# A change to a kernel

A Trainium2 kernel in raw Bass. Each change is traced through the code before it is run; then its result is given, and at the end why.

## The inputs

From the reference program:

~~~python
D_MODEL = 1024
BATCH = 1
SEQ = 256
DEPTH = 1
CTX_LEN = 256
GRID_W = 64
POOL_WINDOWS = (2, 4, 8, 16)
POOL_GROUPS = len(POOL_WINDOWS)
POOL_GROUP_DIM = 128
POOL_WIDTH = POOL_GROUPS * POOL_GROUP_DIM
GLA_HEADS = 4
GLA_DK = D_MODEL // 2
GLA_DV = D_MODEL
GLA_HK = GLA_DK // GLA_HEADS
GLA_HV = GLA_DV // GLA_HEADS
GLA_GATE_RANK = 16
GLA_GATE_NORMALIZER = 16.0
GLA_CHUNK = 64
N_BRANCHES = 2
IN_WIDTHS = (POOL_WIDTH, GLA_DK, GLA_DK, GLA_DV, GLA_DV, N_BRANCHES * D_MODEL, 2 * GLA_GATE_RANK)
IN_SPLITS = tuple(int(s) for s in np.cumsum(IN_WIDTHS)[:-1])
D_IN = int(sum(IN_WIDTHS))
N_GROUPS = 4
EXPERTS_PER_GROUP = 8
N_EXPERTS = N_GROUPS * EXPERTS_PER_GROUP
TOP_K_IN_GROUP = 2
D_EXPERT = D_MODEL // 2
MOD_CHUNKS = 6
EPS = 1e-6
DEPTH_2 = 2
HEAD_DIM = 64
N_MIXERS = 2
MOBA_HEADS = 16
MOBA_BLOCK = 256
MOBA_TOPK = 3
MOBA_Q_CHUNK = 32
DIL_GROUPS = ((128, 1), (512, 4), (2048, 16))
DIL_HEADS_PER_GROUP = 4
DIL_HEADS = DIL_HEADS_PER_GROUP * len(DIL_GROUPS)
def setup_inputs(seed=0):
    out = dict(first_inputs(seed))
    for name, value in second_inputs(seed + 1).items():
        if name != "x":
            out[name + "_2"] = value
    return out
def setup_inputs(seed=0):
    import zlib
    import numpy as np
    out = dict(_drawn_inputs(seed))
    spreads = {}
    factors = {'c_ctx': 3.33,
     'norm1_g': 3.456,
     'gla_a2_f': 3.613,
     'gla_a2_b': 3.747,
     'gla_onorm_g': 6.762,
     'pool_scale': 3.187,
     'router_grp_b': 64.0,
     'router_exp_b': 64.0,
     'norm2_g': 8.0}
    for name, (base, spread) in spreads.items():
        noise = np.random.default_rng([zlib.crc32(name.encode()), seed]).standard_normal(out[name].shape)
        drawn = base * np.exp(spread * noise) if base else spread * noise
        out[name] = jnp.asarray(drawn.astype(out[name].dtype))
    for name, factor in factors.items():
        out[name] = (out[name] * factor).astype(out[name].dtype)
    return out
~~~

## The kernel

This version passes the check below. Parts that the changes do not touch are left out, as marked.

~~~python
import numpy as np
import concourse.bass as bass
from concourse import mybir
from contextlib import ExitStack
P = 128
D = 1024
KT = D // P
T = 256
TT = T // P
CH = 64
NCH = T // CH
NH = 4
HV = 256
DK = NH * P
RANK = 16
# ... lines 16 to 19 left out
FF = 4096
# ... lines 21 to 31 left out
def constants():
# ... lines 33 to 43 left out
    for g, w in enumerate(WINDOWS):
        lo = np.clip(t % CH - w // 2, 0, CH)
        hi = np.clip(t % CH + w // 2, 0, CH)
# ... lines 47 to 56 left out
    at, cols, n = {}, [], 0
    for name, a in parts.items():
        a = np.asarray(a, np.float32)
        at[name] = (n, a.shape[1])
# ... lines 61 to 72 left out
CONST_AT, _ = constants()
# ... lines 74 to 88 left out
TURN = [("x", 0, "A"), ("x", 1, "V")]
for _j in range(EXPERTS_PER_TURN):
    TURN += [("up", _j, "V")] + [("w", 0, "A"), ("w", 1, "V")] * (_j == 0) + [("down", _j, "V")]
TURN_AT = {(kind, j): n for n, (kind, j, _) in enumerate(TURN)}
MODS = (0, 2, 1, 3)
# ... lines 94 to 103 stand in the diff
    for l in range(2):
        for i in range(len(PRODUCTS[l])):
            key = product_half(l, i)[:2]
            order += [key] * (key not in order)
        order += [(f"proj{l}", s) for s in range(2)]
        order += [(f"{kind}{l}", s) for s in range(FF // 512) for kind in ("ff_in", "ff_out")]
    return {key: n for n, key in enumerate(order)}
def bank_plan():
    order = [("vectors", 0, "V")]
# ... lines 113 to 136 left out
    for tt in range(TT):
        order += [("hT", 2 * tt, "A"), ("hT", 2 * tt + 1, "A"), ("router", tt, "A")]
    order += [("logits", 0, "V")]
    order += [("rank", 0, "V"), ("count", 0, "V")]
    order += [("moe", (turn, kind, j), o) for turn in range(TURNS) for kind, j, o in TURN]
# ... lines 142 to 148 stand in the diff
SLAB_AT = slab_plan()
_ORDER = bank_plan()
SLABS = list(SLAB_AT)
# ... lines 152 to 170 left out
NFF = FF // 256
PRE = [("w_in", s, u) for s in (2, 3, 1, 4, 0) for u in range(2)]
HALVES = [("w_in", s, u) for s in range(5, 11) for u in range(2)]
# ... lines 174 to 182 left out
HALF_AT = {key: n for n, key in enumerate(HALVES)}
WB, FB = 2, 3
# ... lines 185 to 196 left out
BANK_AT = {(name, i): n for n, (name, i, _) in enumerate(_ORDER)}
OWNER = [o for _, _, o in _ORDER]
def build(nc, a, out):
# ... lines 200 to 206 left out
    with ctx:
# ... lines 208 to 217 left out
        K1 = 1024
# ... lines 219 to 223 left out
        def at(o, *dims):
            n = int(np.prod(dims))
            assert o + n <= ARENA
            names = " ".join(f"x{i}" for i in range(len(dims)))
            v = arena[:, o:o + n] if o + n <= LOW else above[:, o - LOW:o - LOW + n]
            if len(dims) == 1:
                return v
            return v.rearrange(f"p ({names}) -> p {names}", **{f"x{i}": d for i, d in enumerate(dims)})
# ... lines 232 to 238 left out
        x_mod = at(32 * K1, KT, T)
# ... lines 240 to 285 left out
        dcol = at(17 * K1, TT, P)
        dcomb = at(17 * K1 + 256, T)
        def split_at(name, o, *dims):
# ... lines 289 to 296 stand in the diff
        w3lo = split_at("w3lo", 34 * K1, SLAB // 2)
        hres = at(20 * K1, TT, D)
        rsum_ = at(22 * K1, TT, D)
# ... lines 300 to 306 left out
        by_sin = at(35 * K1 + 512, 2, T)
        att = at(34 * K1, 3, TT, GROUP * HD)
        vt = at(36 * K1, 2, TT, GROUP * HD)
# ... lines 310 to 316 stand in the diff
        hidlo = split_at("hidlo", 45 * K1 + 512, HB, 2, T)
        hhi = split_at("hhi", 20 * K1, KT, T)
        hlo = split_at("hlo", 18 * K1, KT, T)
        chi = split_at("chi", 42 * K1, KT, T)
        clo = split_at("clo", 22 * K1, KT, T)
# ... lines 322 to 339 left out
        mod = sb("mod", [P, 2 * KT, 2])
# ... lines 341 to 381 left out
        bank_full = sem("bank_full")
        freed = {"V": sem("bank_freed_by_vector"), "A": sem("bank_freed_by_scalar")}
# ... lines 384 to 394 left out
        d_hT = sem("dense_tokens_ready")
        d_full = sem("dense_bank_full")
        d_act = sem("dense_scalar_done")
# ... lines 398 to 404 stand in the diff
        def freed_by(g):
            return freed[OWNER[g]], sum(o == OWNER[g] for o in OWNER[:g + 1])
        def moved(eng, name, i):
            eng.wait_ge(*freed_by(BANK_AT[name, i]))
        m0 = BANK_AT["moe", (0, "x", 0)]
# ... lines 410 to 415 left out
        def turn_moved(eng, it, kind, j, back=0):
# ... lines 417 to 420 left out
            eng.wait_ge(freed[o], it * per + before)
        def finished(h):
            name, s, u = HALVES[h]
            if h in SUMMED:
                return summed, SUMMED.index(h) + 1
            if h < MIXER_HALVES:
                mixer_use = {"gla_br": ("ygla", 2 * s + u), "w_in": ("g", 2 * (s - 5) + u) if s < 7 else ("gate", 2 * (s - 7) + u)}
                return bank_full, BANK_AT[mixer_use[name]] + 1
# ... lines 429 to 436 stand in the diff
            k, w = src.shape[1], src.shape[2]
            raw = view(SLAB_AT[name, s], k, w)
            if h in SUMMED:
# ... lines 440 to 450 left out
            hi, lo = (t[:, 0:k * w].rearrange("p (k n) -> p k n", k=k) for t in pair)
# ... lines 452 to 489 left out
        def product_bank(i):
            return acc[:, 0, 512 * (i % 2):512 * (i % 2) + 512]
# ... lines 492 to 510 left out
        def w_in(s):
# ... lines 512 to 536 left out
        def _(sp):
# ... lines 538 to 563 left out
            for (name, s), n in SLAB_AT.items():
# ... lines 565 to 619 left out
                elif s == looped:
                    def loads_of_turn(it):
                        for j in range(looped, looped + per):
                            what, before = slab_freed(moe0 + j - ring_)
# ... lines 624 to 647 left out
        def _(act):
# ... lines 649 to 653 left out
            def take(name, i):
                act.wait_ge(bank_full, BANK_AT[name, i] + 1)
                return bank_of(name, i)
# ... lines 657 to 672 left out
            def split_hi(h):
                if h >= len(HALVES):
                    return
                name, s, _ = HALVES[h]
                n = SLAB_AT[name, s]
                act.wait_ge(landed[SLOT_OF[n]], 16 * NTH[n])
                if PRIOR[h] is not None:
                    act.wait_ge(*finished(PRIOR[h]))
                raw, hi, _ = half_of(h)
                if rotates(h):
                    act.activation(in_half(hi, 0), of_half(raw, 0), ACT.Copy)
                    act.activation(in_half(hi, 1), of_half(raw, 1), ACT.Copy).then_inc(G["whi_ready"], 1)
                else:
                    act.activation(hi, raw, ACT.Copy).then_inc(G["whi_ready"], 1)
            def pre_hi(i):
                raw, hi, _ = pre_half(i)
                n = SLAB_AT[PRE[i][:2]]
                act.wait_ge(landed[SLOT_OF[n]], 16 * NTH[n])
                if i >= 2:
                    act.wait_ge(*pre_finished(i - 2))
                act.activation(hi, raw, ACT.Copy).then_inc(G["prehi_ready"], 1)
# ... lines 694 to 697 left out
            for n, (src, name) in enumerate(((ctok, "ctx"), (xtok, "x"))):
# ... lines 699 to 702 left out
                act.wait_ge(G["square_ready"], TT * n + TT)
                pair = slice(TT * n, TT * n + TT)
                act.activation(nstd[:, pair], nss[:, pair], ACT.Sqrt, bias=oeps[:, 0:1], scale=1.0 / D).then_inc(G["nstd_ready"], 1)
            for i in range(4):
                tt, q = divmod(i, 2)
                b = take("c_tiles", i).rearrange("p (k t) -> p k t", k=4)
                act.activation(cT[:, 4 * q:4 * q + 4, tt * P:(tt + 1) * P], b, ACT.Copy).then_inc(freed["A"], 1)
            def c_affine(q):
                act.wait_ge(G["mod_ready"], q + 1)
                for kt in range(4 * q, 4 * q + 4):
                    act.activation(c_mod[:, kt, :], cT[:, kt, :], ACT.Identity, bias=mod[:, kt, 1:2], scale=scale1[:, 1, kt:kt + 1]).then_inc(G["c_ready"], 1)
            def x_hi(q):
                v = slice(4 * q, 4 * q + 4)
                act.wait_ge(G["h_ready"], 4 * q + 4)
                act.activation(hhi[:, v, :], x_mod[:, v, :], ACT.Copy).then_inc(G["hhi_ready"], 1)
            def c_hi(q):
                v = slice(4 * q, 4 * q + 4)
                act.wait_ge(G["c_ready"], 4 * q + 4)
                act.activation(chi[:, v, :], c_mod[:, v, :], ACT.Copy).then_inc(G["chi_ready"], 1)
            moved(act, "c_tiles", 3)
# ... lines 723 to 729 stand in the diff
            mod_rows(1)
            mod_rows(3)
            c_affine(1)
            x_hi(1)
            c_hi(1)
            b = take("lr", 0)
            act.wait_ge(G["lr_ones"], 1)
            for j in (2, 3):
                p_ = slice(32 * j, 32 * j + RANK)
                act.activation(lrT[p_, :], b[p_, 0:T], ACT.Copy).then_inc(G["lr_part"], 1)
            for tt in range(TT):
                for j in range(4):
                    act.activation(ez[j // 2][:, 2 * (j % 2) + tt, :], take("z", (tt, j)), ACT.Abs).then_inc(G["abs_ready"], 1)
                if tt == 0:
                    pre_hi(2)
# ... lines 745 to 750 stand in the diff
            def value_tokens(i):
# ... lines 752 to 758 stand in the diff
            for i in range(4):
                d, hp = divmod(i, 2)
                b = take("cum", i).rearrange("p (h t) -> p h t", h=2)
                act.activation(dec[:, 0, d, 2 * hp:2 * hp + 2, :], b, ACT.Exp)
                ins = act.activation(dec[:, 1, d, 2 * hp:2 * hp + 2, :], b, ACT.Exp, scale=-1.0)
                ins.then_inc(freed["A"], 1)
            for i in range(4):
                d, tt = divmod(i, 2)
                act.activation(remc[:, d, tt, :], take("remc", i), ACT.Exp).then_inc(freed["A"], 1)
            act.wait_ge(G["L_ready"], 4)
# ... lines 769 to 784 left out
            def state(h):
                if h >= 2:
                    act.wait_ge(bank_full, BANK_AT["o", h - 2] + 1)
                act.activation(S0[:, h % 2, :, :], take("s0", h).rearrange("p (d v) -> p d v", d=2), ACT.Copy).then_inc(freed["A"], 1)
            state(0)
            for h in range(NH):
# ... lines 791 to 794 left out
                ins.then_inc(freed["A"], 1)
# ... lines 796 to 800 left out
            act.activation(orstd[:, :, :], oss[:, :, :], ACT.Sqrt, bias=oeps[:, 0:1], scale=1.0 / HV).then_inc(G["ostd_ready"], 1)
            split_hi(0)
            act.activation(utok[:, 0, :], take("u", 0), ACT.Copy).then_inc(freed["A"], 1)
            split_hi(1)
# ... lines 805 to 813 stand in the diff
                ins = act.activation(gates[:, 2 * i:2 * i + 2, :], b.rearrange("p (k t) -> p k t", k=2), ACT.Sigmoid)
                ins.then_inc(freed["A"], 1)
                if i == 1:
                    moved(act, "oT", 3)
                    act.activation(ghi, gT, ACT.Copy).then_inc(G["ghi_ready"], 1)
            for i in range(4):
                split_hi(12 + i + WB)
                act.wait_ge(G["z_ready"], i + 1)
                v = slice(2 * i, 2 * i + 2)
                act.activation(zhi[:, v, :], sq[:, v, :], ACT.Copy).then_inc(G["zhi_ready"], 1)
            for h in range(16 + WB, MIXER_HALVES):
                split_hi(h)
            def token_std(n, tt, src, dst, eps, bias=0.0):
                act.activation(dst, src, ACT.Square, bias=bias, accum_out=lss[:, tt:tt + 1]).then_inc(G["ssq_ready"], 1)
                act.wait_ge(G["ssq_ready"], TT * n + tt + 1)
                act.activation(lstd[:, tt:tt + 1], lss[:, tt:tt + 1], ACT.Sqrt, bias=oeps[:, eps:eps + 1], scale=1.0 / D).then_inc(G["lstd_ready"], 1)
# ... lines 830 to 876 left out
            for g in range(4):
                p_ = slice(32 * g, 32 * g + 32)
# ... lines 879 to 921 left out
            for l in range(2):
                h0 = HALF_AT[f"qkv{l}", 0, 0]
# ... lines 924 to 980 left out
                else:
# ... lines 982 to 998 left out
                    act.wait_ge(G["share_diff"], 1)
                    act.activation(share[:, :, 0:DIL_H], share[:, :, 0:DIL_H], ACT.Exp).then_inc(G["share_exp"], 1)
# ... lines 1001 to 1011 left out
                split_hi(hf)
                for tt in range(TT):
                    layer_std(2 * l + 1, tt)
                    x_high(2 * l + 1, 2 * tt)
                    x_high(2 * l + 1, 2 * tt + 1)
# ... lines 1017 to 1026 stand in the diff
                if l == 0:
                    split_hi(HALF_AT["qkv1", 0, 0])
                for tt in range(TT):
                    layer_std(2 * l + 2, tt)
# ... lines 1031 to 1036 left out
        def _(dve):
# ... lines 1038 to 1042 left out
            def take(name, i):
                dve.wait_ge(bank_full, BANK_AT[name, i] + 1)
                return bank_of(name, i)
# ... lines 1046 to 1048 left out
            def split_lo(h):
                if h >= len(HALVES):
                    return
                raw, hi, lo = half_of(h)
                dve.wait_ge(G["whi_ready"], h + 1)
                if rotates(h):
                    dve.tensor_tensor(in_half(lo, 0), of_half(raw, 0), in_half(hi.bitcast(F32), 0), ALU.subtract)
                    dve.tensor_tensor(in_half(lo, 1), of_half(raw, 1), in_half(hi.bitcast(F32), 1), ALU.subtract).then_inc(G["split_ready"], 1)
                else:
                    dve.tensor_tensor(lo, raw, hi.bitcast(F32), ALU.subtract).then_inc(G["split_ready"], 1)
            def pre_lo(i):
                raw, hi, lo = pre_half(i)
                dve.wait_ge(G["prehi_ready"], i + 1)
                dve.tensor_tensor(lo, raw, hi.bitcast(F32), ALU.subtract).then_inc(G["prelo_ready"], 1)
# ... lines 1063 to 1072 left out
            dve.tensor_copy(cols[:, :], b[:, 0:NVEC]).then_inc(freed["V"], 1)
# ... lines 1074 to 1084 left out
                dve.tensor_tensor(dst, b, dst, ALU.add).then_inc(freed["V"], 1)
# ... lines 1086 to 1090 left out
                    dve.tensor_scalar(src[:, tt, :], src[:, tt, :], nstd[:, TT * n + tt:TT * n + tt + 1], None, ALU.mult).then_inc(G["tn_ready"], 1)
# ... lines 1092 to 1094 left out
                dve.tensor_copy(xT[:, 4 * q:4 * q + 4, tt * P:(tt + 1) * P], b).then_inc(freed["V"], 1)
            def x_lo(q):
                v = slice(4 * q, 4 * q + 4)
                dve.wait_ge(G["hhi_ready"], q + 1)
                dve.tensor_tensor(hlo[:, v, :], x_mod[:, v, :], hhi[:, v, :].bitcast(F32), ALU.subtract).then_inc(G["hlo_ready"], 1)
            def c_lo(q):
                v = slice(4 * q, 4 * q + 4)
                dve.wait_ge(G["chi_ready"], q + 1)
                dve.tensor_tensor(clo[:, v, :], c_mod[:, v, :], chi[:, v, :].bitcast(F32), ALU.subtract).then_inc(G["clo_ready"], 1)
            for q in range(2):
# ... lines 1105 to 1108 left out
                for r in range(2):
                    ins = dve.scalar_tensor_tensor(scale1[:, r, v], mod[:, KT + 4 * q:KT + 4 * q + 4, r], 1.0, col("norm1_g", 4 * q, 4), ALU.add, ALU.mult)
                ins.then_inc(G["mod_ready"], 1)
                moved(dve, "x_tiles", 3)
                dve.wait_ge(G["mod_ready"], q + 1)
                for kt in range(4 * q, 4 * q + 4):
# ... lines 1115 to 1122 stand in the diff
            b = take("lr", 0)
            for j in range(2):
                p_ = slice(32 * j, 32 * j + RANK)
                if j == 1:
                    dve.wait_ge(G["lr_part"], 2)
                ins = dve.tensor_copy(lrT[p_, :], b[p_, 0:T])
            ins.then_inc(freed["V"], 1)
            for tt in range(TT):
                for j in range(4):
                    dve.wait_ge(G["abs_ready"], 4 * tt + j + 1)
                    dve.tensor_scalar(L[:, 2 * j + tt, :], take("z", (tt, j)), 0.0, None, ALU.min).then_inc(freed["V"], 1)
                if tt == 0:
                    pre_lo(2)
# ... lines 1136 to 1148 stand in the diff
            for d in range(2):
                o = CH - 1 if d == 0 else 0
                dve.tensor_copy(decay[:, d, :, :], dec[:, 0, d, :, :].rearrange("p h (n t) -> p h n t", n=NCH)[:, :, :, o])
                link(dve.tensor_tensor(dec[:, 1, d, :, :], dec[:, 1, d, :, :], kT, ALU.mult))
            moved(dve, "remc", 3)
            for i in range(2):
                dve.wait_ge(G["kc_done"], i + 1)
# ... lines 1156 to 1161 left out
            for i in range(2):
# ... lines 1163 to 1166 left out
                ins.then_inc(freed["V"], 1)
# ... lines 1168 to 1186 left out
                dve.tensor_tensor(dst, src, f.unsqueeze(3).to_broadcast([P, NH, f.shape[2], CH]), ALU.mult).then_inc(G["keys_ready"], 1)
# ... lines 1188 to 1194 left out
                dve.tensor_copy(full_[:, :, end, :], queries[:, :, end, :]).then_inc(G["keys_ready"], 1)
# ... lines 1196 to 1203 left out
            for h in range(NH):
                if h >= 2:
                    dve.wait_ge(bank_full, BANK_AT["o", h - 2] + 1)
                for d in range(2):
# ... lines 1208 to 1212 left out
                    dve.tensor_copy(cross[:, h % 2, d, far], b[:, d, far]).then_inc(freed["V"], 1)
                dve.wait_ge(v_step, n_step[0])
                for k in range(2):
                    dve.tensor_tensor(cross[:, h % 2, k, P * k:P * k + P], diagonal[:, 0, k, :], diagonal[:, 1, k, :], ALU.add).then_inc(G["cross_ready"], 1)
                dve.wait_ge(G["cross_ready"], 2 * h + 2)
# ... lines 1218 to 1220 left out
            dve.wait_ge(G["ostd_ready"], 1)
            link(dve.reciprocal(orstd[:, :, :], orstd[:, :, :]))
            for tt in range(TT):
                v = otok[:, tt, :].rearrange("p (h v) -> p h v", h=NH)
                dve.tensor_tensor(v, v, orstd[:, tt, :].unsqueeze(2).to_broadcast([P, NH, HV]), ALU.mult).then_inc(G["on_ready"], 1)
            split_lo(0)
            split_lo(1)
# ... lines 1228 to 1248 stand in the diff
                if s == 7:
                    dve.wait_ge(G["ghi_ready"], 1)
                    dve.tensor_tensor(glo, gT, ghi.bitcast(F32), ALU.subtract).then_inc(G["glo_ready"], 1)
            dve.wait_ge(bc2_in, 16)
            moved(dve, "mod_bc", 9)
            link(dve.scalar_tensor_tensor(bc_gain2, bc_gain2, 1.0, bc_n2, ALU.add, ALU.mult))
            moved(dve, "gate", 7)
            for i in range(4):
                b = take("ypool", i).rearrange("p (k t) -> p k t", k=2)
                ins = dve.tensor_tensor(sq[:, 2 * i:2 * i + 2, :], b, gates[:, 2 * i:2 * i + 2, :], ALU.mult)
                ins.then_inc(freed["V"], 1)
            def z_low(i):
                dve.wait_ge(G["zhi_ready"], i + 1)
                v = slice(2 * i, 2 * i + 2)
# ... lines 1263 to 1278 stand in the diff
                dve.wait_ge(G["lstd_ready"], TT * n + tt + 1)
                link(dve.reciprocal(lrstd[:, tt:tt + 1], lstd[:, tt:tt + 1]))
            def summed_tile(n, tt):
                if tt == 0:
                    dve.wait_ge(acc_full, n + 1)
                else:
                    last = ("w_o", 1, 1) if n == 0 else HALVES[HALF_AT[f"ff_in{n // 2}", 0, 0] - 1] if n % 2 else (f"ff_out{n // 2 - 1}", FF // 512 - 1, 1)
                    dve.wait_ge(*finished(HALF_AT[last]))
# ... lines 1287 to 1289 left out
            def residual_of_mixer(tt, q):
                f = half[q]
                link(dve.tensor_tensor(tmp[:, tt, f], acc[:, tt, f], bc_g1[:, f], ALU.mult))
                dve.tensor_tensor(xres[:, tt, f], tmp[:, tt, f], xres[:, tt, f], ALU.add).then_inc(G["x1_ready"], 1)
            def gained(tt, q, n):
                dve.wait_ge(G["x1_ready"], n)
# ... lines 1296 to 1299 left out
                    dve.scalar_tensor_tensor(h2tok[:, tt, f], tmp[:, tt, f], lrstd[:, tt:tt + 1], bc_sh2[:, f], ALU.mult, ALU.add).then_inc(G["ht_ready"], 1)
# ... lines 1301 to 1325 left out
            dve.tensor_tensor(gdiff, lgg, of_tiles(gm), ALU.subtract).then_inc(G["lg_diff"], 1)
# ... lines 1327 to 1333 left out
            dve.scalar_tensor_tensor(next_, one, -3.0e38, lge, ALU.mult, ALU.add).then_inc(freed["V"], 1)
# ... lines 1335 to 1342 left out
            dve.tensor_tensor(chosen[:, :, :].rearrange(by_group, g=NG), eq, of_groups(grp), ALU.mult).then_inc(G["chosen_ready"], 1)
            dve.tensor_tensor(m2, m2, m1, ALU.subtract).then_inc(G["lg_diff"], 1)
# ... lines 1345 to 1348 left out
                dve.tensor_tensor(pick.rearrange("p a (j s) -> p a j s", s=SLOTS), slots, at_, ALU.is_equal).then_inc(G["pick_ready"], 1)
# ... lines 1350 to 1357 left out
            dve.tensor_tensor(pos[:, :, 0:NE], rank, chosen[:, :, :], ALU.mult).then_inc(freed["V"], 1)
# ... lines 1359 to 1368 left out
            dve.tensor_tensor(comb[:, :, 0:NE].rearrange(by_group, g=NG), one, of_groups(grp), ALU.mult).then_inc(G["comb_ready"], 1)
# ... lines 1370 to 1373 left out
            dve.tensor_scalar(flag[:, :], n_over[:, 0:1], float(CAP), None, ALU.is_gt).then_inc(G["flag_ready"], 1)
# ... lines 1375 to 1380 left out
                    dve.tensor_copy(dst, b).then_inc(freed["V"], 1)
# ... lines 1382 to 1403 left out
                    dve.tensor_copy(dcol, over[:, :, bass.ds(e, 1)].to_broadcast([P, TT, P])).then_inc(G["dcol_ready"], 1)
# ... lines 1405 to 1412 left out
                        dve.tensor_tensor(v, v, dcomb.unsqueeze(1).to_broadcast([P, 2, T]), ALU.mult).then_inc(G["dsilu_scaled"], 1)
# ... lines 1414 to 1425 left out
                dve.tensor_tensor(xlo[:, 4 * q:4 * q + 4, tt * P:(tt + 1) * P], b, v, ALU.subtract).then_inc(freed["V"], 1)
# ... lines 1427 to 1430 left out
                    dve.scalar_tensor_tensor(hres[:, tt, f], acc[:, tt, f], lrstd[:, tt:tt + 1], fin_g[:, f], ALU.mult, ALU.mult).then_inc(G["ht_ready"], 1)
# ... lines 1432 to 1468 left out
            for l in range(2):
                h0 = HALF_AT[f"qkv{l}", 0, 0]
# ... lines 1471 to 1482 left out
                    dve.scalar_tensor_tensor(by_sin, b, scale, st, ALU.mult, ALU.mult).then_inc(G["rope_read"], 1)
                    dve.wait_ge(*rotated_by(l, i))
                    dve.tensor_tensor(dst[:, 0, :], by_cos[:, 0, :], by_sin[:, 1, :], ALU.subtract)
                    dve.tensor_tensor(dst[:, 1, :], by_cos[:, 1, :], by_sin[:, 0, :], ALU.add).then_inc(G["rot_ready"], 1)
                def masked(g, j):
# ... lines 1488 to 1491 left out
                    dve.tensor_tensor(sc[:, j, :], ring[:, j, 0:SC_W], masks[:, g if l else 0, :], ALU.add).then_inc(G["masked"], 1)
# ... lines 1493 to 1496 left out
                    dve.tensor_reduce(nmax[:, 1, h:h + 1], sc[:, j, P:SC_W], AX.X, ALU.max, negate=True).then_inc(G["max_ready"], 1)
# ... lines 1498 to 1507 left out
                    dve.tensor_tensor(by_head(att[:, g % 3, :, :]), src, f, ALU.mult).then_inc(G["scaled_ready"], 1)
# ... lines 1509 to 1516 left out
                def low(g):
# ... lines 1518 to 1520 left out
                    dve.tensor_tensor(attlo[:, v, :], b, atthi[:, v, :].bitcast(F32), ALU.subtract).then_inc(G["attlo_ready"], 1)
# ... lines 1522 to 1541 left out
                else:
# ... lines 1543 to 1568 left out
                    dve.tensor_tensor(grouped(f12), over_groups(least[:, :, :]), grouped(n12), ALU.subtract).then_inc(G["share_diff"], 1)
                    dve.wait_ge(G["exp_ready"], heads_before(1, 3))
                    dve.wait_ge(G["share_exp"], 1)
# ... lines 1572 to 1575 left out
                    for g in range(2):
                        dve.wait_ge(G["att_ready"], g + 1)
# ... lines 1578 to 1580 left out
                    dve.wait_ge(G["weighted_done"], groups_before(1, 2) + 1)
# ... lines 1582 to 1584 left out
                    split_lo(h1_ + 2)
                hf = HALF_AT[f"ff_in{l}", 0, 0]
                split_lo(hf)
                layer_norm(2 * l + 1, ln_mix, (ln_in[0], 32 * (l + 1)))
                for i in range(1, FB):
# ... lines 1590 to 1606 stand in the diff
                if l == 0:
                    split_lo(HALF_AT["qkv1", 0, 0])
                layer_norm(2 * l + 2, ln_mlp, (ln_in[1], 32 * (l + 1)))
                if l == 0:
                    split_lo(HALF_AT["qkv1", 0, 0] + 1)
        @block.tensor
        def _(pe):
            def bank(name, i):
                g = BANK_AT[name, i]
                if g >= RB:
                    pe.wait_ge(*freed_by(g - RB))
                return bank_of(name, i)
# ... lines 1619 to 1622 left out
            def full(ins):
                ins.then_inc(bank_full, 1)
            def done(ins):
                ins.then_inc(used, 1)
# ... lines 1627 to 1649 left out
            def weights(h):
                pe.wait_ge(G["split_ready"], h + 1)
                return half_of(h)[1:]
            def f_half(b, h, hi, lo, ks=KT):
                wh, wl = weights(h)
                for kt in range(ks):
                    for j in range(2):
                        m = slice(j * P, (j + 1) * P)
# ... lines 1658 to 1664 stand in the diff
                    if w is wl:
                        pe.wait_ge(G["split_ready"], h + 1)
                    for kt in range(KT):
                        if kt % 4 == 0 and x is xlo:
                            moved(pe, "xT", (n, 2 + kt // 4))
# ... lines 1670 to 1679 stand in the diff
            full(pe.transpose(b[:, 0:NVEC], rows[0:NVEC, :], ident[0:NVEC, 0:NVEC]))
            for n, (name, src) in enumerate((("c_tiles", ctok), ("x_tiles", xtok))):
                for i in range(4):
                    pe.wait_ge(G["tn_ready"], TT * n + i // 2 + 1)
                    turn(name, i, src, *divmod(i, 2))
            def mod_rows(s):
                if s == 0:
                    pe.wait_ge(G["scol_ready"], 1)
# ... lines 1688 to 1710 left out
            def t_columns(h, hi, lo, tt):
                wh, wl = weights(h)
# ... lines 1713 to 1723 left out
            def t_half(h, hi, lo, k0, first, last, f0, tiles=(0, 1), ready=None):
                wh, wl = weights(h)
# ... lines 1726 to 1754 left out
            def keys_x(u, passes, i):
                _, wh, wl = pre_half(u)
# ... lines 1757 to 1765 left out
            def t_pre(o, i, hi, lo, tt):
                u = PRE[i][2]
                _, wh, wl = pre_half(i)
                t_ = slice(tt * P, (tt + 1) * P)
                for k in range(KT // 2):
# ... lines 1771 to 1773 left out
                    ins = pe.matmul(o, lo[:, kt, t_], wh[:, k, :], start=False, stop=(kt == KT - 1), skip_group_check=True)
                return ins
            for s in MODS[:2]:
                mod_rows(s)
            for s in MODS[:2]:
# ... lines 1779 to 1786 stand in the diff
                mod_rows(s)
            for s in MODS[2:]:
                mod_cols(s)
            pe.wait_ge(G["clo_ready"], 1)
# ... lines 1791 to 1793 left out
            for kt in range(KT):
                pe.wait_ge(G["h_ready"], kt + 1)
                pe.wait_ge(G["c_ready"], kt + 1)
# ... lines 1797 to 1801 left out
            def gates_of(tt):
                moved(pe, "lr", 0)
                for j in range(4):
                    p_ = slice(32 * j, 32 * j + RANK + 1)
# ... lines 1806 to 1851 left out
            banks = [bank("qT", i) for i in range(2)]
            for u in range(2):
                pe.wait_ge(G["prelo_ready"], 4 + u + 1)
                _, wh, wl = pre_half(4 + u)
# ... lines 1856 to 1954 left out
            def z_ready(kt):
# ... lines 1956 to 2007 left out
            def experts(it, first, last=False):
# ... lines 2009 to 2039 left out
                for j in range(EXPERTS_PER_TURN):
# ... lines 2041 to 2070 left out
                    for i in range(2):
                        if not first or j or i:
                            pe.wait_ge(G["put_done"], it * 8 * EXPERTS_PER_TURN + (8 * j + 4 * i))
                        for g in range(4):
                            tt, p_ = (g + i) % 2, slice(32 * g, 32 * g + 32)
# ... lines 2076 to 2113 left out
            turned_tokens(1, hres)
            for l in range(2):
                h0 = HALF_AT[f"qkv{l}", 0, 0]
                def project(i, kt):
# ... lines 2118 to 2124 stand in the diff
                    wh, wl = weights(h0 + i) if kt == 0 else half_of(h0 + i)[1:]
                    b = product_bank(i)
                    for j in range(2):
                        o, first, last = b[:, j * T:(j + 1) * T], kt == 0 and j == 0, kt == KT - 1
# ... lines 2129 to 2136 left out
                    if kt == KT - 1:
                        ins.then_inc(G["projected"], 1)
                def scores(g):
                    pe.wait_ge(G["rot_ready"], 2 * groups_before(l, g) + 2)
                    if g:
                        pe.wait_ge(G["pT_ready"], heads_before(l, g))
# ... lines 2143 to 2145 left out
                    for tt, keys in ((0, P), (1, T)):
                        o = slice(P * tt, P * tt + keys)
                        for half in range(2):
                            for j in range(GROUP):
                                p_ = slice(32 * j, 32 * j + 32)
# ... lines 2151 to 2159 left out
                def weighted(g, j):
# ... lines 2161 to 2165 left out
                    b, p_ = output_bank(l), pT[g % 2 if l else 0][:, j, :]
# ... lines 2167 to 2181 left out
                def proj_step(g, tt, k):
                    if tt == 0 and k == 0:
                        pe.wait_ge(G["attlo_ready"], groups_before(l, g) + 1)
                    wh, wl = weights(h1_ + g) if tt == 0 and k == 0 else half_of(h1_ + g)[1:]
                    t_ = slice(tt * P, (tt + 1) * P)
                    hi, lo = atthi[:, 2 * g + k, t_], attlo[:, 2 * g + k, t_]
# ... lines 2188 to 2228 left out
                else:
# ... lines 2230 to 2248 left out
                    for g in range(2):
                        pe.wait_ge(G["pT_ready"], heads_before(1, 2) + 2 + g)
# ... lines 2251 to 2259 left out
                        for k in range(2):
                            proj_step(g, tt, k)
                    proj_last(2)
# ... lines 2263 to 2272 stand in the diff
                hidden_in(0)
                for i in range(1, NFF):
                    hidden_in(i)
                    if i < NFF - 1:
                        hidden_out(i - 1).then_inc(summed, 1)
                hidden_out(NFF - 2, (0,))
                hidden_out(NFF - 1, (0,))
                hidden_out(NFF - 2, (1,)).then_inc(summed, 1)
                i = NFF - 1
                t_columns(HALF_AT[f"ff_out{l}", i // 2, i % 2], hidhi[:, i % HB], hidlo[:, i % HB], 1).then_inc(summed, 1)
# ... lines 2283 to 2301 left out
~~~

## The check

Each version is built for the chip and then run in the instruction-level simulator with its race detector on. The run must end, and the outputs must be finite and agree with the reference within bounds. A version can fail by a data race, a semaphore race, a deadlock, NaN or inf, wrong values, a read of memory that it has not written, or a refusal by the build. The simulator fills memory that was never written with NaN and refuses most reads of bytes that still belong to an earlier tile. The race detector takes semaphore waits and drains, with what follows from them, as order. Queue order serves between TensorE's matmuls and transposes, except in the row-tile case below; on another engine it does not order a compute instruction's write after an earlier compute instruction's read, whatever the distance. It also counts as data races, when nothing orders them, two engines on one PSUM bank and 32-partition quadrant, reads included; two matmuls from different row tiles of one tiling mode into one bank and quadrant; and two Pool instructions in which different Q7 cores both read or both write the same 16 partitions, the cores being counted from each operand's start partition. A wait on an engine's compute instruction covers its earlier compute instructions. Most reads of SBUF or PSUM bytes last written under another tensor's name are refused, padding included.

## Change 1, to the kernel above

~~~diff
--- before.py
+++ after.py
@@ -94,10 +94,10 @@
 MIXER_SLOT = {("mod", 0): 2, ("mod", 2): 1, ("mod", 1): 6, ("mod", 3): 2, ("w_in", 2): 0, ("w_in", 3): 1, ("w_in", 1): 0,
               ("w_in", 4): 1, ("w_in", 0): 0, ("w_in", 5): 1, ("w_in", 6): 2, ("w_in", 7): 3, ("w_in", 8): 0, ("w_in", 9): 1,
               ("w_in", 10): 2, ("pool_br", 0): 3, ("gla_br", 0): 0, ("gla_br", 1): 1, ("w_o", 0): 2, ("w_o", 1): 3}
-MIXER_SLOT.update({("mod", s): 2 for s in range(4, 12)})
+MIXER_SLOT.update({("mod", s): 1 if s == 9 else 2 for s in range(4, 12)})
 def slab_plan():
     order = [("mod", 0), ("mod", 2), ("w_in", 2), ("mod", 1), ("mod", 3), ("w_in", 3), ("mod", 4), ("mod", 5), ("w_in", 1), ("mod", 6), ("w_in", 4), ("mod", 7), ("w_in", 0)]
-    order += [("mod", 8), ("w_in", 5), ("mod", 9), ("mod", 10), ("mod", 11)]
+    order += [("mod", 8), ("mod", 9), ("mod", 10), ("w_in", 5), ("mod", 11)]
     order += [("w_in", s) for s in range(6, 11)]
     order += [("pool_br", 0), ("gla_br", 0), ("gla_br", 1), ("w_o", 0), ("w_o", 1)]
     order += [("moe", s) for s in range(3 * NE)]
@@ -142,7 +142,7 @@
     order += [("xT", (0, i), "V") for i in range(4)]
     for l in range(2):
         order += [("xT", (2 * l + 1, i), "V") for i in range(4)]
-        order += [(f"ff{l}", i, "A") for i in range(FF // 256)]
+        order += [(f"ff{l}", (i, j), "V") for i in range(FF // 256) for j in range(2)]
         if l == 0:
             order += [("xT", (2, i), "V") for i in range(4)]
     return order
@@ -289,8 +289,8 @@
             t = nc.alloc_sbuf_tensor_at(name, [P, int(np.prod(dims))], F32R, offset=arena_at + 4 * o)
             names = " ".join(f"x{i}" for i in range(len(dims)))
             return t[:, :].rearrange(f"p ({names}) -> p {names}", **{f"x{i}": d for i, d in enumerate(dims)})
-        xhi = split_at("xhi", 18 * K1, KT, T)
-        xlo = split_at("xlo", 16 * K1, KT, T)
+        xboth = split_at("xboth", 16 * K1, 2, KT, T)
+        xlo, xhi = xboth[:, 0, :, :], xboth[:, 1, :, :]
         whi = split_at("whi", 24 * K1, WB, SLAB // 2)
         wlo = split_at("wlo", 28 * K1, WB, SLAB // 2)
         w3hi = split_at("w3hi", 36 * K1, SLAB // 2)
@@ -310,7 +310,8 @@
         rot = at(37 * K1, 2, 2, T)
         sc = at(44 * K1, GROUP, SC_W)
         masks = at(44 * K1 + 6 * SC_W, 3, SC_W)
-        hsq = at(32 * K1, 2, 512)
+        hsq = at(32 * K1, 2, 2, T)
+        hsum = at(33 * K1, 2, 2, T)
         squared = [at(45 * K1 + 512, D), at(42 * K1, D)]
         HB = 3
         hidhi = split_at("hidhi", 44 * K1, HB, 2, T)
@@ -398,7 +399,7 @@
         d_vec = sem("dense_hidden_ready")
         v_step = sem("vector_step")
         a_step = sem("scalar_step")
-        names = "x1_ready ssq_ready lstd_ready centred_sum ht_ready hid_ready hhi_ready hlo_ready chi_ready clo_ready prehi_ready prelo_ready pre_used kT_done kc_done kT_ready ghi_ready glo_ready zhi_ready zlo_ready abs_ready L_ready lr_ones whi_ready split_ready xhi_ready xlo_ready atthi_ready chosen_ready flag_ready pick_ready put_ready dcol_ready dsilu_scaled scol_zero scol_ready square_ready nstd_ready tn_ready mod_ready c_ready exp1_ready lr_part keys_ready cross_ready h_ready ez_ready ostd_ready on_ready z_ready lg_diff rexp_ready comb_ready ssq_half out_stored eps_ready ttok_ready gain_ready s1_ready hidT_ready put_done projected rope_read rot_ready value_ready scored masked max_ready exp_ready turned_done pT_ready weighted_done att_ready share_diff share_exp scaled_ready crossed_done attlo_ready".split()
+        names = "x1_ready ssq_ready lstd_ready centred_sum ht_ready hid_ready hlow_ready hsq_ready hhi_ready hlo_ready chi_ready clo_ready prehi_ready prelo_ready pre_used kT_done kc_done kT_ready ghi_ready glo_ready zhi_ready zlo_ready abs_ready L_ready lr_ones whi_ready split_ready xhi_ready xlo_ready atthi_ready chosen_ready flag_ready pick_ready put_ready dcol_ready dsilu_scaled scol_zero scol_ready square_ready nstd_ready tn_ready mod_ready c_ready exp1_ready lr_part keys_ready cross_ready h_ready ez_ready ostd_ready on_ready z_ready lg_diff rexp_ready comb_ready ssq_half out_stored eps_ready ttok_ready gain_ready s1_ready hidT_ready put_done projected rope_read rot_ready value_ready scored masked max_ready exp_ready turned_done pT_ready weighted_done att_ready share_diff share_exp scaled_ready crossed_done attlo_ready".split()
         G = {n: sem(n) for n in names}
         def bank_of(name, i):
             return ring[:, BANK_AT[name, i] % RB, :]
@@ -429,8 +430,7 @@
             l, i = int(name[-1]), 2 * s + u
             if name[:-1] == "qkv":
                 return G["projected"], l * len(PRODUCTS[0]) + h - HALF_AT[name, 0, 0] + 1
-            name = f"ff{l}"
-            return bank_full, BANK_AT[name, i] + 1
+            return bank_full, BANK_AT[f"ff{l}", (i, 1)] + 1
         def half_of(h):
             name, s, u = HALVES[h]
             src = slab_source(name, s)
@@ -723,7 +723,6 @@
             mod_rows(0)
             mod_rows(2)
             pre_hi(0)
-            x_hi(0)
             c_affine(0)
             c_hi(0)
             pre_hi(1)
@@ -745,6 +744,7 @@
             act.wait_ge(G["abs_ready"], 8)
             for half in range(2):
                 act.activation(ez[half], ez[half], ACT.Exp, scale=-1.0).then_inc(G["exp1_ready"], 1)
+            pre_hi(3)
             for half in range(2):
                 act.wait_ge(G["exp1_ready"], half + 1)
                 act.activation(ez[half], ez[half], ACT.Ln, bias=1.0).then_inc(G["ez_ready"], 1)
@@ -752,7 +752,6 @@
                 s, j = divmod(i, 4)
                 dst = (vx, vc)[j // 2]
                 act.activation(dst[:, j % 2, 512 * s:512 * s + 512], take("v", i), ACT.Copy).then_inc(freed["A"], 1)
-            pre_hi(3)
             mod_rows(4)
             value_tokens(0)
             value_tokens(1)
@@ -805,9 +804,11 @@
             act.activation(utok[:, 1, :], take("u", 1), ACT.Copy).then_inc(freed["A"], 1)
             for i in range(4):
                 b = take("g", i)
-                split_hi(i + WB)
+                if i < 3:
+                    split_hi(i + WB)
                 ins = act.activation(gT[:, 2 * i:2 * i + 2, :], b.rearrange("p (k t) -> p k t", k=2), ACT.Silu)
                 ins.then_inc(freed["A"], 1)
+            split_hi(3 + WB)
             for i in range(8):
                 b = take("gate", i)
                 split_hi(4 + i + WB)
@@ -1017,10 +1018,16 @@
                 for i in range(1, FB):
                     split_hi(hf + i)
                 for i in range(NFF):
-                    b = take(f"ff{l}", i)
-                    if NFF * l + i >= 2:
-                        act.wait_ge(G["hid_ready"], 3 * (NFF * l + i - 2) + 3)
-                    act.activation(hsq[:, i % 2, :], b, ACT.Relu).then_inc(freed["A"], 1)
+                    c = NFF * l + i
+                    for j in range(2):
+                        b = take(f"ff{l}", (i, j))
+                        if c >= 2 and j == 0:
+                            act.wait_ge(G["hsq_ready"], c - 1)
+                        act.activation(hsum[:, i % 2, j, :], b[:, 0:T], ACT.Copy).then_inc(G["hlow_ready"], 1)
+                    act.wait_ge(G["hsq_ready"], c + 1)
+                    if i >= HB:
+                        act.wait_ge(*finished(HALF_AT[f"ff_out{l}", (i - HB) // 2, (i - HB) % 2]))
+                    act.activation(hidhi[:, i % HB, :, :], hsq[:, i % 2, :, :], ACT.Copy).then_inc(G["hid_ready"], 1)
                     for j in (2 * i + 2, 2 * i + 3):
                         if FB <= j < 2 * NFF:
                             split_hi(hf + j)
@@ -1115,8 +1122,10 @@
                     dve.tensor_scalar(x_mod[:, kt, :], xT[:, kt, :], scale1[:, 0, kt:kt + 1], mod[:, kt, 0:1], ALU.mult, ALU.add).then_inc(G["h_ready"], 1)
                 dve.wait_ge(G["h_ready"], 4 * q + 4)
                 if q == 0:
+                    dve.tensor_copy(hhi[:, v, :], x_mod[:, v, :]).then_inc(G["hhi_ready"], 1)
+                x_lo(q)
+                if q == 0:
                     pre_lo(0)
-                x_lo(q)
                 c_lo(q)
                 if q == 0:
                     pre_lo(1)
@@ -1136,13 +1145,13 @@
             for i in range(2):
                 dve.wait_ge(G["kT_done"], i + 1)
                 dve.tensor_copy(kT[:, 2 * i:2 * i + 2, :], kT_bank(i).rearrange("p (h t) -> p h t", h=2)).then_inc(G["kT_ready"], 1)
+            pre_lo(3)
             moved(dve, "z", (1, 3))
             for half in range(2):
                 dve.wait_ge(G["ez_ready"], half + 1)
                 for st in (2 * half, 2 * half + 1):
                     v = L[:, 2 * st:2 * st + 2, :]
                     dve.tensor_tensor(v, v, ez[half][:, 2 * (st % 2):2 * (st % 2) + 2, :], ALU.subtract).then_inc(G["L_ready"], 1)
-            pre_lo(3)
             mod_bc(4)
             dve.wait_ge(G["kT_ready"], 2)
             moved(dve, "cum", 3)
@@ -1228,21 +1237,23 @@
             for i in range(2):
                 ins = dve.tensor_copy(pooled[:, 2 * i:2 * i + 2, :], take("pool", i).rearrange("p (g t) -> p g t", g=2))
                 ins.then_inc(freed["V"], 1)
+            split_lo(WB)
             for i in range(2):
                 b = take("y1", i).rearrange("p (g t) -> p g t", g=2)
                 dve.tensor_scalar(y1[:, 2 * i, :], b[:, 0, :], col("pool_scale", 2 * i), None, ALU.mult)
                 ins = dve.tensor_scalar(y1[:, 2 * i + 1, :], b[:, 1, :], col("pool_scale", 2 * i + 1), None, ALU.mult)
                 ins.then_inc(freed["V"], 1)
-            for i in range(4):
-                split_lo(i + WB)
+            split_lo(1 + WB)
+            split_lo(2 + WB)
             for i in range(4):
                 tt, q = divmod(i, 2)
                 b = take("oT", i).rearrange("p (k r t) -> p k r t", k=2, r=2)
-                moved(dve, "g", 3)
+                moved(dve, "g", (1, 3)[q])
                 for r in range(2):
                     v = gT[:, 4 * q:4 * q + 4, tt * P:(tt + 1) * P].rearrange("p (k r) t -> p k r t", r=2)[:, :, r, :]
                     ins = dve.scalar_tensor_tensor(v, b[:, :, r, :], col("gla_onorm_g", r), v, ALU.mult, ALU.mult)
                 ins.then_inc(freed["V"], 1)
+            split_lo(3 + WB)
             for s in range(7, 11):
                 split_lo(4 + 2 * (s - 7) + WB)
                 split_lo(4 + 2 * (s - 7) + 1 + WB)
@@ -1263,16 +1274,14 @@
                 dve.tensor_tensor(zlo[:, v, :], sq[:, v, :], zhi[:, v, :].bitcast(F32), ALU.subtract).then_inc(G["zlo_ready"], 1)
             for i in range(4):
                 b = take("ygla", i).rearrange("p (k t) -> p k t", k=2)
-                split_lo(12 + i + WB)
                 v = gates[:, KT + 2 * i:KT + 2 * i + 2, :]
                 ins = dve.tensor_tensor(v, b, v, ALU.mult)
                 ins.then_inc(freed["V"], 1)
                 moved(dve, "ygla", i)
                 z = sq[:, 2 * i:2 * i + 2, :]
                 dve.tensor_tensor(z, z, v, ALU.add).then_inc(G["z_ready"], 1)
-                if i:
-                    z_low(i - 1)
-            z_low(3)
+                split_lo(12 + i + WB)
+                z_low(i)
             split_lo(16 + WB)
             split_lo(16 + 1 + WB)
             def rstd(n, tt):
@@ -1590,17 +1599,17 @@
                     split_lo(hf + i)
                 for i in range(NFF):
                     c = NFF * l + i
-                    moved(dve, f"ff{l}", i)
-                    v = hsq[:, i % 2, :]
-                    dve.tensor_tensor(v, v, v, ALU.mult).then_inc(G["hid_ready"], 1)
-                    if i >= HB:
-                        dve.wait_ge(*finished(HALF_AT[f"ff_out{l}", (i - HB) // 2, (i - HB) % 2]))
-                    dve.wait_ge(G["hid_ready"], 3 * c + 1)
-                    v3 = v.rearrange("p (k t) -> p k t", k=2)
-                    hi = hidhi[:, i % HB, :, :]
-                    dve.tensor_copy(hi, v3).then_inc(G["hid_ready"], 1)
-                    dve.wait_ge(G["hid_ready"], 3 * c + 2)
-                    dve.tensor_tensor(hidlo[:, i % HB, :, :], v3, hi.bitcast(F32), ALU.subtract).then_inc(G["hid_ready"], 1)
+                    s, v = hsum[:, i % 2, :, :], hsq[:, i % 2, :, :]
+                    for j in range(2):
+                        b = take(f"ff{l}", (i, j))
+                        dve.wait_ge(G["hlow_ready"], 2 * c + j + 1)
+                        dve.tensor_tensor(s[:, j, :], b[:, T:2 * T], s[:, j, :], ALU.add).then_inc(freed["V"], 1)
+                    moved(dve, f"ff{l}", (i, 1))
+                    if c >= 2:
+                        dve.wait_ge(G["hid_ready"], 2 * c - 2)
+                    dve.scalar_tensor_tensor(v, s, 0.0, s, ALU.max, ALU.mult).then_inc(G["hsq_ready"], 1)
+                    dve.wait_ge(G["hid_ready"], 2 * c + 1)
+                    dve.tensor_tensor(hidlo[:, i % HB, :, :], v, hidhi[:, i % HB, :, :].bitcast(F32), ALU.subtract).then_inc(G["hid_ready"], 1)
                     for j in (2 * i + 2, 2 * i + 3):
                         if FB <= j < 2 * NFF:
                             split_lo(hf + j)
@@ -1658,7 +1667,16 @@
                         ins = three(b[:, j * T:(j + 1) * T], wh[:, kt, m], wl[:, kt, m], hi[:, kt, :], lo[:, kt, :],
                                     kt == 0 and j == 0, kt == ks - 1)
                 full(ins)
-            def first_half(b, h, n):
+            def pair_half(banks, h):
+                wh, wl = weights(h)
+                for j, b in enumerate(banks):
+                    m = slice(j * P, (j + 1) * P)
+                    for kt in range(KT):
+                        pe.matmul(b.rearrange("p (s t) -> p s t", s=2), wh[:, kt, m], xboth[:, :, kt, :], start=(kt == 0), stop=False,
+                                  skip_group_check=True)
+                        ins = pe.matmul(b[:, T:2 * T], wl[:, kt, m], xhi[:, kt, :], start=False, stop=(kt == KT - 1), skip_group_check=True)
+                    full(ins)
+            def first_half(bank_part, h, n, done):
                 _, wh, wl = half_of(h)
                 pe.wait_ge(G["whi_ready"], h + 1)
                 for w, x in ((wh, xhi), (wh, xlo), (wl, xhi)):
@@ -1670,10 +1688,11 @@
                         elif kt % 4 == 0 and w is wh:
                             pe.wait_ge(G["xhi_ready"], 4 * n + 2 + kt // 4 + 1)
                         for j in range(2):
-                            ins = pe.matmul(b[:, j * T:(j + 1) * T], w[:, kt, j * P:(j + 1) * P], x[:, kt, :],
-                                            start=(w is wh and x is xhi and kt == 0 and j == 0), stop=(w is wl and kt == KT - 1),
-                                            skip_group_check=True)
-                return ins
+                            o, opens = bank_part(j, x is xlo)
+                            ins = pe.matmul(o, w[:, kt, j * P:(j + 1) * P], x[:, kt, :], start=(w is wh and x is xhi and kt == 0 and opens),
+                                            stop=(w is wl and kt == KT - 1), skip_group_check=True)
+                            if w is wl and kt == KT - 1:
+                                done(j, ins)
             pe.wait_ge(ident_in, 16)
             pe.wait_ge(rows_in, 16 * len(VEC_ROWS))
             b = bank("vectors", 0)
@@ -1779,8 +1798,8 @@
                 mod_cols(s)
             kept_busy(acc[:, 1, 512:], 8, P)
             pe.wait_ge(G["prehi_ready"], 1)
-            for p_, (what, n) in enumerate(((G["hhi_ready"], 1), (G["prelo_ready"], 1), (G["hlo_ready"], 1))):
-                pe.wait_ge(what, n)
+            for p_, what in ((0, G["hhi_ready"]), (2, G["hlo_ready"]), (1, G["prelo_ready"])):
+                pe.wait_ge(what, 1)
                 for i in range(2):
                     keys_x(0, (p_,), i)
             for s in MODS[2:]:
@@ -2118,7 +2137,12 @@
                     kind, g = PRODUCTS[l][i]
                     if i == 0:
                         if kt == 0:
-                            first_half(product_bank(0), h0, 2 * l).then_inc(G["projected"], 1)
+                            def half_bank(j, low):
+                                return product_bank(0)[:, j * T:(j + 1) * T], j == 0
+                            def half_done(j, ins):
+                                if j:
+                                    ins.then_inc(G["projected"], 1)
+                            first_half(half_bank, h0, 2 * l, half_done)
                         return
                     if kt == 0 and i >= 2:
                         product_read(pe, l, i - 2)
@@ -2263,10 +2287,13 @@
                 turned_tokens(2 * l + 2, hres)
                 def hidden_in(i):
                     h = HALF_AT[f"ff_in{l}", i // 2, i % 2]
+                    banks = [bank(f"ff{l}", (i, j)) for j in range(2)]
                     if i == 0:
-                        full(first_half(bank(f"ff{l}", 0), h, 2 * l + 1))
+                        def bank_part(j, low):
+                            return banks[j][:, 0:T] if low else banks[j][:, T:2 * T], True
+                        first_half(bank_part, h, 2 * l + 1, lambda j, ins: full(ins))
                     else:
-                        f_half(bank(f"ff{l}", i), h, xhi, xlo)
+                        pair_half(banks, h)
                 def hidden_out(i, tiles=(0, 1)):
                     pe.wait_ge(G["hid_ready"], 3 * (NFF * l + i) + 3)
                     return t_half(HALF_AT[f"ff_out{l}", i // 2, i % 2], hidhi[:, i % HB], hidlo[:, i % HB], 0, i == 0, i == NFF - 1, 0, tiles)
~~~

### Trace

1. The diff, hunk by hunk.
 - Slab plan: `("mod", 9)` moves to slot 1; mod 9 and mod 10 load before `("w_in", 5)`.
 - Bank plan: `ff{l}` goes from 16 single banks owned by A to 32 banks `(i, j)` owned by V.
 - Arena: `xboth` [2, KT, T] at 16 K1 replaces `xlo`, `xhi`. `hsq` is 32 K1 to 33 K1; new `hsum` is 33 K1 to 34 K1.
 - Semaphores: `hlow_ready` and `hsq_ready` added; `finished` for `ff_in` names bank `(i, 1)`.
 - Scalar: `x_hi(0)` removed; `pre_hi(3)` earlier; `split_hi(3 + WB)` after the `g` loop; feed-forward loop rewritten.
 - Vector: `hhi` copy for q = 0; `pre_lo(3)` earlier; `split_lo` and `z_low` moved; `oT` waits on `g` 1 or 3; feed-forward loop rewritten.
 - TensorE: `pair_half` new, `first_half` takes callbacks, `keys_x` passes reordered, `project` and `hidden_in` adapted. `hidden_out` appears as context only.

2. Slabs. Slot 1 now runs w_in 4, mod 9, w_in 5; slot 2 runs mod 8, mod 10, mod 11 among its tiles. The release waits and the consumers of mod 9 are in left-out lines, so the order of that load against its readers cannot be closed here.

3. `hhi`. Does a semaphore now have two unordered writers? Vector makes increment 1 with `dve.tensor_copy(hhi[:, v, :], x_mod[:, v, :])`. Scalar makes increment 2 in `x_hi(1)`, after `act.wait_ge(G["h_ready"], 8)`. The last four of those `h_ready` increments come from Vector instructions behind the copy, and a wait covers earlier instructions of that engine. Order holds. The copy itself follows `dve.wait_ge(G["h_ready"], 4)`, and `x_lo(0)` waits for `hhi_ready` 1.

4. `keys_x` passes. The old enumeration paired pass 0 with `hhi_ready`, 1 with `prelo_ready`, 2 with `hlo_ready`; the new tuple keeps each pairing and changes only the sequence. The start and stop flags inside `keys_x` are left out.

5. Moved splits. `pre_hi` still runs 0, 1, 2, 3 and `pre_lo` likewise. `split_hi` keeps ascending order: i + WB for 0 to 2, then 3 + WB, then 4 + WB onward. Vector does WB, 1 + WB, 2 + WB, the `oT` reads, 3 + WB, then 4 + WB onward. `split_lo(WB)` before the `y1` takes needs Scalar to pass `take("g", 0)`; whether bank `g` 0 waits for `y1` depends on left-out plan lines.

6. `oT`. For q = 0 the code touches `gT[:, 0:4]`, filled by `g` 0 and 1; `moved(dve, "g", 1)` covers it. For q = 1, chunks 4 to 7 come from `g` 2 and 3, covered by index 3.

7. `z_low(i)` directly after `split_lo(12 + i + WB)`. Scalar does `split_hi(12 + i + WB)`, then waits `z_ready` i + 1, then increments `zhi_ready`. Vector has already issued `z_ready` i + 1 before either wait. No circle.

8. Feed-forward arithmetic. `pair_half` streams `xboth[:, :, kt, :]`, 2 × 256 = 512 columns, into one 2 KiB bank, with start at kt = 0 on the whole bank. The low half gets wh·xlo; the high half gets wh·xhi plus wl·xhi. In `first_half` start comes only with xhi at kt = 0 on columns T to 2T. The Trainium skill's PSUM page says that this clears the bits of the whole bank on the written quadrants, so the later xlo matmul overwrites its own clear columns on its first visit and accumulates afterwards. Vector sums the halves and forms max(s, 0)·s, which is relu squared. Values close.

9. PSUM and SBUF sharing there. Scalar reads `b[:, 0:T]` and increments `hlow_ready`; Vector waits 2c + j + 1 before reading the bank, so the two engines do not overlap. `hsum` reuse at c ≥ 2 waits `hsq_ready` c − 1, the square that read chunk c − 2. `hsq` reuse waits `hid_ready` 2c − 2.

10. What does `hid_ready` count now? Per chunk: one by Scalar at the `hidhi` copy, one by Vector at the `hidlo` subtract. That gives 2 per chunk, 2c + 2 after chunk c. Vector's wait `2 * c + 1` and its `2 * c - 2` agree. The old loop made three increments (square, copy, subtract).

11. Readers of `hid_ready` on TensorE. `hidden_out` still has `pe.wait_ge(G["hid_ready"], 3 * (NFF * l + i) + 3)`. NFF = 4096 / 256 = 16. Does any trip fail to reach its value? For l = 0:
 - i = 1: `hidden_in(0)` and `hidden_in(1)` have been issued, then `hidden_out(0)` waits 3. Chunks 0 and 1 give 4. It passes.
 - i = 2: `hidden_out(1)` waits 6. Chunks 0 to 2 give 6. It passes.
 - i = 3: `hidden_out(2)` waits 9. Chunks 0 to 3 give 8.
 The ninth increment is Scalar's `hidhi` copy for chunk 4, which needs `take("ff0", (4, 0))`, filled by `hidden_in(4)`. That call sits after `hidden_out(2)` in the TensorE stream, and TensorE is stopped at the wait.

12. Could the other engines stop before 8? Scalar at trip 3 waits for `finished` of ff_out half 0, which `hidden_out(0)` supplies. The splits at trip 1 need ff_out 0 finished, and those at trip 2 need ff_out 1 finished; both come after waits 3 and 6, reached as in step 11 because each chunk's `hidhi` and `hidlo` precede the splits of that trip. So trip 3 reaches 8 and then everything stands still. Even without interleaving, the last chunk of layer 0 would want 48 where only 32 increments exist in that layer.

13. Is there a different writer of `hid_ready`? The printed feed-forward loops of both engines carry the only visible increments, and Vector's own thresholds assume two per chunk, so an extra hidden increment would break them. The shortfall stands.

14. Weighing. The slab reorder, the use of 33 K1 by `hsum`, and the `g`/`y1` bank order rest partly on left-out lines and show no fault. The stale factor 3 in `hidden_out` stops TensorE at layer 0, chunk 3 on every schedule, with Scalar and Vector then waiting for chunk 4. The forecast is a hang.

Verdict before the run: it deadlocks (chance of passing: 2 in 100).

### Result

The version deadlocked.

~~~text
DeadlockException: Deadlock detected!
simulate(): machine quiescent with 7 timeline(s) still parked — deadlock:
  Core 0: ACT waits for PE, PE waits for ACT.
  The program has branches, so an instruction said to be still to come may never run.
  Core 0: ACT is stuck at I-1220 (Activation, kernel.py:686): accumulated_half_done (Sem130) is 10 and must be >= 11. PE I-8400 (Matmult, kernel.py:1755) would add 1, but comes 24 instructions after I-8376, where PE is stuck; 32 more instructions would add to it.
  Core 0: PE is stuck at I-8376 (EventSemaphore, just before kernel.py:1753): hid_ready (Sem147) is 8 and must be >= 9. ACT I-1228 (Activation, kernel.py:1030) would add 1, but comes 5 instructions after I-1220, where ACT is stuck; 55 more instructions would add to it.
  Core 0: PL is stuck at I-10934 (EventSemaphore): barrier_Pool_Activation_PE_DVE_SP_gather (Sem96) is 0 and must be >= 4. SP I-10931 (Drain, just after kernel.py:645) would add 1, but comes 40 instructions after I-436, where SP is stuck; 3 more instructions would add to it.
  Core 0: SP is stuck at I-436 (DMACopy, kernel.py:541): split_ready (Sem168) is 45 and must be >= 46. DVE I-2915 (TensorTensor, kernel.py:1065) would add 1, but DVE is stuck at it; 66 more instructions would add to it.
  Core 0: DVE is stuck at I-2915 (TensorTensor, kernel.py:1065): whi_ready (Sem167) is 45 and must be >= 46. ACT I-1220 (Activation, kernel.py:686) would add 1, but ACT is stuck at it; 66 more instructions would add to it.
~~~

## Trying a fix

Steps 10 and 11 found it. `hid_ready` is 8 and PE's `hidden_out(2)` wants 9. ACT, inside a split, needs `accumulated_half_done` 11 while it stands at 10, which that same TensorE call would supply. The threshold must count two increments per chunk: 2 * (NFF * l + i) + 2.

~~~diff
--- before.py
+++ after.py
@@ -2296,5 +2296,5 @@
                         pair_half(banks, h)
                 def hidden_out(i, tiles=(0, 1)):
-                    pe.wait_ge(G["hid_ready"], 3 * (NFF * l + i) + 3)
+                    pe.wait_ge(G["hid_ready"], 2 * (NFF * l + i) + 2)
                     return t_half(HALF_AT[f"ff_out{l}", i // 2, i % 2], hidhi[:, i % HB], hidlo[:, i % HB], 0, i == 0, i == NFF - 1, 0, tiles)
                 hidden_in(0)
~~~

After chunk c the count is 2c + 2, so `hidden_out(2)` passes at 6. Scalar's next `hidhi` copy waits for a square that Vector issues after `hidlo` of chunk c, so no later increment can stand in for a missing one. Layer 1 starts from 32, which the formula includes. What remains is a fault hidden until now: later users of `hsum`'s bytes, or a left-out reader of `hid_ready`. Neither shows in printed lines, so a pass is likely. Chance of passing: 88 in 100.

The patched version passed the check.

The run confirms that the factor 2 ends the hang and that no second fault was hidden for the check; the patched version was not run on a chip. The patch cures the fault: each wait of `hidden_out` now asks for the count that its chunk's `hidlo` subtract completes. It gives up nothing of the change. The change's other hunks passed together, not singly.

## Why change 1 failed

The deciding rule comes from the code's own counts: a cumulative threshold must be no less than the number of increments made up to and including the one that the reader needs, and no more than the number that can be made while the waiting engine stands there. Before the change, square, copy and subtract made three per chunk, and the factor 3 in `hidden_out` counted those. The Trainium skill's page on debugging hangs names unsatisfiable semaphore waits as a cause of hangs, so a chip would hang too (not run).

The trace in hindsight. The forecast of a hang was right, and step 11 decided it. Step 14 is false in "Scalar and Vector then waiting for chunk 4": ACT had not reached that take but stood in a `split_hi`, and DVE stood in the `split_lo` that waits for it. Step 12's account of which splits need which `ff_out` half rests on left-out lines; the message fits it. Steps 2, 4 and 5 left doubts that rest on left-out lines; the patched version keeps those edits and passed, which settles them for the check.

To carry over. When a change alters how many increments a loop makes per trip on a semaphore, recount the threshold of every wait on that semaphore, including those on engines whose lines the diff leaves as context.
